# A change to a kernel

A Trainium2 kernel in raw Bass. Each change is traced through the code before it is run; then its result is given, and at the end why.

## The inputs

From the reference program:

~~~python
D_MODEL = 1024
BATCH = 1
SEQ = 1024
DEPTH = 2
CHUNK = 64
HEAD_DIM = 64
N_HEADS_A = 8
N_HEADS_B = 8
D_A = N_HEADS_A * HEAD_DIM
D_B = N_HEADS_B * HEAD_DIM
D_MIX = D_A + D_B
IN_COLS = 2 * D_A + 3 * D_B
GMLP_BLOCK = 128
ATT_LEFT_CHUNKS = 8
ATT_BAND = (ATT_LEFT_CHUNKS + 1) * CHUNK
REL_CLIP = 128
N_REL = 2 * REL_CLIP + 1
CONV_WIDTH = 31
D_CONV = D_MODEL
D_FF = ((-(-8 * D_MODEL // 3)) + 255) // 256 * 256
N_EVEN = (DEPTH + 1) // 2
N_ODD = DEPTH // 2
EPS = 1e-6
NEG_INF = -1e30
kernel_name = "hybrid_gmlp_relattn_conformerconv_encoder"
_drawn_inputs = setup_inputs
def setup_inputs(seed: int = 0) -> dict:
    key = jax.random.key(seed)
    ks = jax.random.split(key, 24)
    f32 = jnp.float32
    nrm = lambda k, shape, scale: jax.random.normal(k, shape, f32) * scale
    return {
        "x": nrm(ks[0], (BATCH, SEQ, D_MODEL), 1.0),
        "w_in": nrm(ks[1], (N_EVEN, D_MODEL, IN_COLS), D_MODEL ** -0.5),
        "w_out": nrm(ks[2], (N_EVEN, D_MIX, D_MODEL), D_MIX ** -0.5),
        "a_ln_g": 1.0 + nrm(ks[3], (N_EVEN, D_A), 0.05),
        "a_ln_b": nrm(ks[4], (N_EVEN, D_A), 0.02),
        "a_ws": nrm(ks[5], (N_EVEN, N_HEADS_A, GMLP_BLOCK, GMLP_BLOCK), GMLP_BLOCK ** -0.5),
        "a_bs": 1.0 + nrm(ks[6], (N_EVEN, N_HEADS_A, GMLP_BLOCK), 0.1),
        "b_rel": nrm(ks[7], (N_EVEN, N_HEADS_B, N_REL), 0.2),
        "c_w1": nrm(ks[8], (N_ODD, D_MODEL, 2 * D_CONV), D_MODEL ** -0.5),
        "c_b1": nrm(ks[9], (N_ODD, 2 * D_CONV), 0.02),
        "c_dw": nrm(ks[10], (N_ODD, CONV_WIDTH, D_CONV), CONV_WIDTH ** -0.5),
        "c_bdw": nrm(ks[11], (N_ODD, D_CONV), 0.02),
        "c_ln_g": 1.0 + nrm(ks[12], (N_ODD, D_CONV), 0.05),
        "c_ln_b": nrm(ks[13], (N_ODD, D_CONV), 0.02),
        "c_w2": nrm(ks[14], (N_ODD, D_CONV, D_MODEL), D_CONV ** -0.5),
        "c_b2": nrm(ks[15], (N_ODD, D_MODEL), 0.02),
        "g_mix": 1.0 + nrm(ks[16], (DEPTH, D_MODEL), 0.05),
        "g_ffn": 1.0 + nrm(ks[17], (DEPTH, D_MODEL), 0.05),
        "f_wg": nrm(ks[18], (DEPTH, D_MODEL, D_FF), D_MODEL ** -0.5),
        "f_wu": nrm(ks[19], (DEPTH, D_MODEL, D_FF), D_MODEL ** -0.5),
        "f_wd": nrm(ks[20], (DEPTH, D_FF, D_MODEL), D_FF ** -0.5),
        "g_final": 1.0 + nrm(ks[21], (D_MODEL,), 0.05),
    }
def setup_inputs(seed=0):
    import zlib
    import numpy as np
    out = dict(_drawn_inputs(seed))
    spreads = {}
    factors = {'a_ln_g': 2.973,
     'a_ln_b': 7.28,
     'b_rel': 4.524,
     'c_b1': 5.29,
     'c_bdw': 3.173,
     'c_ln_b': 6.085,
     'c_b2': 3.855,
     'c_ln_g': 2.754}
    for name, (base, spread) in spreads.items():
        noise = np.random.default_rng([zlib.crc32(name.encode()), seed]).standard_normal(out[name].shape)
        drawn = base * np.exp(spread * noise) if base else spread * noise
        out[name] = __import__('jax').numpy.asarray(drawn.astype(out[name].dtype))
    for name, factor in factors.items():
        out[name] = (out[name] * factor).astype(out[name].dtype)
    return out
~~~

## The kernel

This version passes the check below. Parts that the changes do not touch are left out, as marked.

~~~python
from contextlib import ExitStack
import concourse.bass as bass
from concourse import mybir
F32 = mybir.dt.float32
F32R = mybir.dt.float32r
ALU = mybir.AluOpType
ACT = mybir.ActivationFunctionType
AX = mybir.AxisListType
P = 128
T = 1024
D = 1024
NT = D // P
HALF = 512
HEADS = 8
HD = 64
D_FF = 2816
FT = D_FF // P
GROUPS = (8, 8, 6)
CONV_W = 31
PAD = CONV_W - 1
POOL_TAPS = (0, 8) + (10,) * (NT - 3) + (7,)
PE_TAPS = (0,) * (NT - 2) + (12, 10)
EPS = 1e-6
NEG = -1e30
QUAD = 4
PAIR = 2
BAND = 640
SKEW = 256
EXT = 384
PROBS = 4
UNITS = 16
AHEAD = 4
FILL = (4, 4, 4, 4, 4, 4, 3, 3, 2) + (0,) * 7
HALF_ENDS = (1, 3, 5, 8)
DMA_RING = 1024
SBUF_FREE = DMA_RING + 128
IN_CHUNKS = 20
PRE_CHUNKS = 14
COLS = {}
# ... lines 40 to 44 left out
N_COLS = _at
def build(nc, x, w_in, w_out, w_ws, b_bs, ln_g, ln_b, rel_ext, rel_far, per_channel, w_c1, w_c2, w_gu, w_dn, out):
    ctx = ExitStack()
    with ctx:
        K = 1024
        X0, PH, PL, RAW, WH, WL, RS, CON, ARENA = (SBUF_FREE + n for n in (
            0, 32 * K, 64 * K, 96 * K, 112 * K, 120 * K, 128 * K, 132 * K, 132 * K + 3328))
        QH, QL, TMP = ARENA, ARENA + 32 * K, ARENA + 64 * K
        def at(name, shape, offset, dt=F32):
            return nc.alloc_sbuf_tensor_at(name, shape, dt, offset=offset)
        xt = at("xt", [P, NT, T], X0)
        p_hi = at("p_hi", [P, NT, T], PH, F32R)
        p_lo = at("p_lo", [P, NT, T], PL, F32R)
        q_hi = at("q_hi", [P, NT, T], QH, F32R)
# ... lines 59 to 69 left out
        assert N_COLS * 4 <= 1536
        au = at("au", [P, 8, T], QH)
        vb_tok = at("vb_tok", [P, 8, 512], QH)
        vb = at("vb", [P, 4, T], QL)
# ... lines 74 to 83 left out
        k_next = at("k_next", [P, T], QL + 12 * K)
        yb = at("yb", [P, 3, T], QL)
        probs_t = at("probs_t", [P, BAND], TMP + 20 * K)
        skew_fix = at("skew_fix", [P, 2, SKEW], TMP + 8 * K)
# ... lines 88 to 102 left out
        ps = nc.alloc_psum_tensor("ps", [P, 8, HALF], F32)
        def pair(j):
            return ps[:, 2 * j:2 * j + 2, :].rearrange("p a n -> p (a n)")
        rel_rows = nc.dram_tensor("rel_rows", (P, HEADS * EXT), F32, kind="Internal").ap()
        def sem(name):
            return nc.alloc_semaphore(name)
# ... lines 109 to 119 left out
        ln_stats, ln_var_ready, ln_root, va_step = sem("ln_stats"), sem("ln_var_ready"), sem("ln_root"), sem("va_step")
        gates_done, gates_evacuated, ya_ready = sem("gates_done"), sem("gates_evacuated"), sem("ya_ready")
        mix_hi_ready, mix_ready, mix_last_ready = sem("mix_hi_ready"), sem("mix_ready"), sem("mix_last_ready")
        qk_fixed, v_fixed, skew_fixed, yb_taken = sem("qk_fixed"), sem("v_fixed"), sem("skew_fixed"), sem("yb_taken")
        half_done, half_taken = sem("half_done"), sem("half_taken")
        scores_done, near_biased, near_ready = sem("scores_done"), sem("near_biased"), sem("near_ready")
        shift_ready, exp_done, prob_step, probs_ready = sem("shift_ready"), sem("exp_done"), sem("prob_step"), sem("probs_ready")
        probs_turned, probs_t_ready, pv_done = sem("probs_turned"), sem("probs_t_ready"), sem("pv_done")
        yb_hi_ready, skew_masked, mask_set = sem("yb_hi_ready"), sem("skew_masked"), sem("mask_set")
        silu_done, product_ready, act_hi_ready, act_ready = sem("silu_done"), sem("product_ready"), sem("act_hi_ready"), sem("act_ready")
        sigmoid_done, tap_done, z_cleared = sem("sigmoid_done"), sem("tap_done"), sem("z_cleared")
# ... lines 131 to 137 left out
        def before(n, counts):
            return sum(counts[:n]) if type(n) is int else n * counts[2] + (sum(counts[:2]) - 2 * counts[2])
        def scaled_before(n):
            return before(n, POOL_TAPS)
        def folded_before(n):
            return before(n, [max(taps - 1, 0) for taps in POOL_TAPS])
        VE_TAPS = [CONV_W - a - b for a, b in zip(POOL_TAPS, PE_TAPS)]
        def taps_before(n):
            return before(n, [taps + 1 for taps in VE_TAPS])
        def conv_pairs(body, pe_like):
            body(0)
            with pe_like.Fori(1, NT // 2 - 1) as i:
                body(i)
            body(NT // 2 - 1)
        def keys(t):
            tiles = min(t + 1, 5)
            near = min(tiles, 2) * P
            return tiles, near, tiles * P - near
        START = 1
# ... lines 157 to 175 left out
        def _(sp):
            def load_pairs(c0, first, pairs, src):
                with sp.Fori(first, pairs) as r:
                    i = sp.snap(r)
                    for j in range(PAIR):
                        sp.wait_ge(w_lo_ready, i * PAIR + (c0 + j - 1))
                        s = src(i, j)
                        sp.dma_start(raw[:, j, 0:s.shape[-1]], s).then_inc(raw_loaded[j], 16)
# ... lines 184 to 197 left out
            sp.dma_start(rel_rows, bass.AP(tensor=rel_ext.tensor, offset=0, ap=[[0, P], [1, HEADS * EXT]])).then_inc(rel_spread, 16)
            load_pairs(0, 2, PRE_CHUNKS // PAIR, lambda i, j: w_in[i * PAIR + j])
            sp.wait_ge(rel_spread, 16)
            sp.wait_ge(gates_done, 4)
            sp.wait_ge(va_step, 24)
            sp.dma_start(skew[:, :, :], bass.AP(tensor=rel_rows.tensor, offset=P - 1, ap=[[HEADS * EXT - 1, P], [EXT, HEADS], [1, SKEW]])
                         ).then_inc(skew_loaded, 16)
            load_pairs(0, PRE_CHUNKS // PAIR, IN_CHUNKS // PAIR, lambda i, j: w_in[i * PAIR + j])
            load_pairs(c_out, 0, NT // PAIR, lambda i, j: w_out[i * PAIR + j])
            for layer in range(2):
# ... lines 208 to 218 left out
        def _(pool):
# ... lines 220 to 227 left out
            def low(c, s):
                pool.wait_ge(w_hi_ready, c + 1)
                pool.tensor_tensor(w_lo[:, s, :], raw[:, s, :], w_hi[:, s, :].bitcast(F32), ALU.subtract).then_inc(w_lo_ready, 1)
            def split_low(first, last):
                with pool.Fori(first, last) as i:
                    for j in range(PAIR):
                        low(i * PAIR + j, j)
            split_low(0, (IN_CHUNKS + 2) // PAIR)
            for n in range(NT - 1):
                pool.wait_ge(mix_hi_ready, n + 1)
                y = au[:, 4 + n, :] if n < 4 else yb[:, n - 4, :]
                pool.tensor_tensor(p_lo[:, n, :], y, p_hi[:, n, :].bitcast(F32), ALU.subtract).then_inc(mix_ready, 1)
            split_low((IN_CHUNKS + 2) // PAIR, (c_conv + 6) // PAIR)
            def conv_sums(i):
                for e in range(2):
                    n = i * 2 + e
                    peeled = type(n) is int
                    taps = POOL_TAPS[n + 1 if peeled and n + 1 < NT else 2]
                    acc = pool_sum[(e + 1) % 2]
                    splits = not peeled or n + 2 < NT - 0 and n < NT - 2
                    for k in range(1, taps if not (peeled and n + 1 >= NT) else 0):
                        if splits and k in (taps // 3, 2 * taps // 3):
                            low(n * 2 + (c_conv + 6 + (0 if k == taps // 3 else 1)), 0 if k == taps // 3 else 1)
                        if k == 1:
# ... lines 252 to 263 left out
            for n in range(1, NT, 2):
                pool.wait_ge(s_hi_ready, n + 1)
                pool.tensor_tensor(p_lo[:, n, :], silus[n % 4][:, :], p_hi[:, n, :].bitcast(F32), ALU.subtract).then_inc(s_odd_ready, 1)
            split_low((c_conv + 18) // PAIR, chunks // PAIR)
        @block.tensor
        def _(pe):
            def product(j, k, m_hi, m_lo, tiles, bank, halves=(0, 1)):
                hi, lo = (w[:, j % 2, k * P:(k + 1) * P] for w in (w_hi, w_lo))
                for n, (w, m) in enumerate(((hi, m_hi), (hi, m_lo), (lo, m_hi))):
                    for half in halves:
                        last = pe.matmul(ps[:, bank(half), :], w, m[:, k, half * HALF:(half + 1) * HALF],
                                         start=(k == 0 and n == 0), stop=(k == tiles - 1 and n == 2))
                return last
            def chunk(c, j, m_hi, m_lo, tiles, ready=None, free=None):
                pe.wait_ge(w_lo_ready, c + 1)
                if type(c) is not int or c >= QUAD:
                    pe.wait_ge(evacuated, c - 3)
                if free is not None:
                    pe.wait_ge(*free)
                for k in range(tiles):
                    if ready is not None:
                        pe.wait_ge(*ready(k))
                    last = product(j, k, m_hi, m_lo, tiles, lambda half: 2 * j + half)
                last.then_inc(gemm_done, 1)
            def quad(c, m_hi, m_lo, tiles, ready=None, free=None, stats=None):
                after = 1 if stats == 0 else 0
                for j in range(QUAD):
                    if j == 3 and stats is not None:
                        pe.wait_ge(root_ready, stats + 1)
                    chunk(c + j, j, m_hi, m_lo, tiles, ready if j == 0 else None, free(j) if free else None)
                    if j == after and stats is not None:
                        norm_stats(stats)
            def quads(c0, n, m_hi, m_lo, tiles, ready, stats=None):
                first = 0
                if stats is not None:
                    quad(c0, m_hi, m_lo, tiles, ready, stats=stats)
                    first = 1
                with pe.Fori(first, n) as i:
                    quad(i * QUAD + c0, m_hi, m_lo, tiles, ready)
            def norm_stats(k):
                pe.wait_ge(sum_added, 9 * (k + 1))
                for half in range(2):
                    last = pe.matmul(ps[:, 6 + half, :], ones[:, :], sumsq[:, half * HALF:(half + 1) * HALF], start=True, stop=True)
                last.then_inc(stats_done, 1)
            def h_of(k):
                return lambda t: (h_ready, NT * k + t + 1)
            def sum_columns(tile):
                for b in range(8):
                    last = pe.matmul(ps[:, 6, b:b + 1], tile[:, b * P:(b + 1) * P], ones[:, 0:1], start=True, stop=True)
                last.then_inc(column_sums, 1)
            def spread(r):
                for b in range(8):
                    pe.wait_ge(column_step, r * 9 + b + 2)
                    last = pe.matmul(ps[:, 4 + b // 4, (b % 4) * P:(b % 4 + 1) * P], ones[:, :], diagonals[:, b, :], start=True, stop=True)
                last.then_inc(rows_ready, 1)
            pe.sem_inc(pv_done, START)
            pe.sem_inc(probs_turned, PROBS)
            pe.wait_ge(consts_set, 1)
            quads(0, 2, p_hi, p_lo, NT, h_of(0), stats=0)
            pe.wait_ge(ident_set, 2)
            pe.wait_ge(gelu_done, 4)
            pe.wait_ge(evacuated, 8)
            for b in range(8):
                for m in range(4):
                    last = pe.transpose(ps[:, b, m * P:(m + 1) * P], au[:, m, b * P:(b + 1) * P], ident[:, :])
                last.then_inc(va_turned, 1)
            quad(8, p_hi, p_lo, NT, free=lambda j: (va_copied, 2 * j + 2))
            pe.wait_ge(va_step, 24)
            pe.wait_ge(ws_masked, 1)
            for m in range(4):
                pe.wait_ge(evacuated, 9 + m)
                for b in range(8):
                    for hh in range(2):
                        h = 2 * m + hh
                        last = pe.matmul(ps[64 * hh:64 * hh + 64, 2 * m + b // 4, (b % 4) * P:(b % 4 + 1) * P],
                                         va_tok[:, b, h * HD:(h + 1) * HD], ws[:, h, :], start=True, stop=True)
                last.then_inc(gates_done, 1)
            for j in range(2):
                chunk(12 + j, j, p_hi, p_lo, NT, free=(gates_evacuated, j + 1))
            for n, b in enumerate((4, 5, 6, 7, 0, 1, 2, 3)):
                if n == 0:
                    pe.wait_ge(gates_evacuated, 4)
                elif n >= 4:
                    pe.wait_ge(evacuated, 13 + b // 2)
                for m in range(4):
                    last = pe.transpose(ps[:, b, m * P:(m + 1) * P], vb[:, m, b * P:(b + 1) * P], ident[:, :])
                last.then_inc(vb_turned, 1)
            pe.wait_ge(mask_set, 2)
# ... lines 352 to 372 left out
            def turn(m, u):
                pe.wait_ge(probs_ready, m * UNITS + (u + 1))
                pe.wait_ge(probs_t_ready, START + m * UNITS + u)
                for k in range(keys(u // 2)[0]):
                    last = pe.transpose(ps[:, 4 + k // 4, (k % 4) * P:(k % 4 + 1) * P], probs[:, u % PROBS, k * P:(k + 1) * P], ident[:, :])
                last.then_inc(probs_turned, 1)
            def values(m, u, final):
                t, hh = u // 2, u % 2
                tiles = keys(t)[0]
# ... lines 382 to 385 left out
                if u == 6:
                    pe.wait_ge(v_fixed, m * 2 + 2)
                if hh == 0 and final and t >= 1:
                    pe.wait_ge(mix_last_ready, t)
                elif hh == 0:
                    pe.wait_ge(yb_taken, m * 8 + (t + 1))
                for k in range(tiles):
                    last = pe.matmul(ps[64 * hh:64 * hh + 64, 6, 0:P], v_fix[:, b0 + k, 64 * hh:64 * hh + 64],
                                     probs_t[:, k * P:(k + 1) * P], start=(k == 0), stop=(k == tiles - 1))
                last.then_inc(pv_done, 1)
            def heads(m, final):
                filled = 0
                for s in range(UNITS):
                    if not final:
                        for _ in range(FILL[s]):
                            n, k = filled // NT, filled % NT
                            j, half = n // 2, n % 2
                            if k == 0:
                                pe.wait_ge(half_taken, START + m * 4 + n)
                                pe.wait_ge(w_lo_ready, m * 2 + (PRE_CHUNKS + j + 1))
                            last = product(j, k, p_hi, p_lo, NT, lambda _: 7, (half,))
                            if k == NT - 1:
                                last.then_inc(half_done, 1)
                            filled += 1
                    values(m, s, final)
                    if s + 1 < UNITS:
                        turn(m, s + 1)
                    elif not final:
                        turn(m + 1, 0)
                    if s + AHEAD < UNITS:
                        scores(m, s + AHEAD)
                    elif not final:
                        scores(m + 1, s + AHEAD - UNITS)
            for u in range(AHEAD):
                scores(0, u)
            turn(0, 0)
            with pe.Fori(0, 3) as m:
                heads(m, False)
            heads(3, True)
            pe.sem_inc(gemm_done, IN_CHUNKS - PRE_CHUNKS)
            quad(c_out, p_hi, p_lo, NT, lambda k: (mix_last_ready, 8) if k == NT - 1 else (mix_ready, k + 1))
            quad(c_out + QUAD, p_hi, p_lo, NT)
            for layer in range(2):
                if layer == 1:
                    def conv_chunk(c, j, ready=None):
                        pe.wait_ge(w_lo_ready, c + 1)
                        pe.wait_ge(evacuated, c - 1)
                        for k in range(NT):
                            if ready is not None:
                                pe.wait_ge(*ready(k))
                            last = product(j, k, q_hi, q_lo, NT, lambda half: 2 * j + half)
                        last.then_inc(gemm_done, 1)
                    def conv_total(n, first=False, last=False):
                        pe.wait_ge(tap_done, START + taps_before(n + 1))
                        for half in range(2):
                            step = pe.matmul(ps[:, half, :], ones[:, :], y[:, n, half * HALF:(half + 1) * HALF], start=first, stop=last)
                        if last:
                            step.then_inc(cln_sums, 1)
# ... lines 444 to 448 left out
                    def conv_step(i):
                        for e in range(2):
                            n = i * 2 + e
                            peeled = type(n) is int
                            if not peeled or n + 2 < NT:
                                conv_chunk(n * 2 + (c_conv + 4), 0)
                            if not peeled or n + 2 < NT:
                                conv_chunk(n * 2 + (c_conv + 5), 1)
                    conv_pairs(conv_step, pe)
                    def conv_taps(n, into):
                        e, taps = n % 2, PE_TAPS[n]
                        pe.wait_ge(evacuated, c_conv + 2 * (NT - 1) + into + 1)
                        pe.wait_ge(z_ready, START + n + 1)
                        pe.wait_ge(diagonals_set, sum(PE_TAPS[:n + 1]))
                        for k in range(taps):
                            for half in range(2):
                                at_z = VE_TAPS[n] + k + half * HALF
                                last = pe.matmul(ps[:, 2 * into + half, :], tap_diagonals[e][:, k, :], z_pad[e][:, at_z:at_z + HALF],
                                                 start=(k == 0), stop=(k == taps - 1))
                        last.then_inc(pe_taps_done, 1)
# ... lines 469 to 476 left out
                    spread(0)
                    quads(c_proj, 2, p_hi, p_lo, NT, lambda k: ((s_even_ready, s_odd_ready)[k % 2], k // 2 + 1))
                done = FT * layer
                for n, (c_up, c_dn, g, f0) in enumerate(ffn_at[layer]):
                    norm = 1 + 2 * layer
                    quads(c_up, 2 * g // QUAD, q_hi, q_lo, NT, h_of(norm), stats=norm if n == 0 else None)
                    base = done + f0
                    quads(c_dn, 2, p_hi, p_lo, g, lambda k: (act_ready, START + base + k + 1))
            pe.wait_ge(sum_added, 9 * 5)
            sum_columns(sumsq[:, :])
            spread(1)
        @block.scalar
        def _(se):
            def apart():
                se.wait_ge(eps_set, 1)
            def split_ahead(c, j, read=None):
                s = j % PAIR
                if type(c) is int and c + 2 >= chunks:
                    return
                q = c + (2 - s)
                se.wait_ge(raw_loaded[s], q * 8 + 16)
                if type(c) is not int or c >= 0:
                    se.wait_ge(*(read or (gemm_done, c + 1)))
                se.activation(w_hi[:, s, :], raw[:, s, :], ACT.Copy).then_inc(w_hi_ready, 1)
            def quads(c0, n, work=None, tail=False):
                def body(i, c):
                    for j in range(QUAD):
                        split_ahead(c + j, j)
                        if work is not None:
                            work(i, j, c + j)
                with se.Fori(0, n - 1 if tail else n) as i:
                    body(i, i * QUAD + c0)
                if tail:
                    body(n - 1, (n - 1) * QUAD + c0)
            def prepare(k, n, gain, hi, split=True, square_too=True):
                if not square_too:
                    se.activation(hi[:, n, :], xt[:, n, :], ACT.Copy, scale=gain).then_inc(h_hi_ready, 1)
                    return
                se.wait_ge(sum_added, n + (9 * k + 1))
                if type(n) is not int:
                    apart()
                if split:
                    se.activation(hi[:, n, :], xt[:, n, :], ACT.Copy, scale=gain).then_inc(h_hi_ready, 1)
                se.activation(square[:, :], xt[:, n, :], ACT.Square).then_inc(squared, 1)
            def root_of_columns(r):
                se.wait_ge(column_sums, r + 1)
                se.activation(small[:, 32:40], ps[:, 6, 0:8], ACT.Sqrt, bias=eps, scale=1.0 / D).then_inc(column_root, 1)
            def root(k):
                se.wait_ge(stats_done, k + 1)
                se.activation(rstd[:, :], pair(3), ACT.Sqrt, bias=eps, scale=1.0 / D).then_inc(root_ready, 1)
            def gain(name, n):
                return chan[:, bass.ds(n + COLS[name], 1)]
            se.sem_inc(exp_done, START)
            se.sem_inc(probs_t_ready, START)
            split_ahead(-2, 0)
            se.wait_ge(chan_loaded, 16)
            for n in range(NT):
                se.wait_ge(x_loaded[n], 16)
                prepare(0, n, gain("g_mix", n), p_hi, square_too=False)
                if n == 3:
                    split_ahead(-1, 1)
            for n in range(NT):
                if n:
                    se.wait_ge(sum_added, n)
                se.activation((square, rstd)[n % 2][:, :], xt[:, n, :], ACT.Square).then_inc(squared, 1)
                if n == 4:
                    split_ahead(0, 0)
            se.wait_ge(sum_added, 9)
            se.wait_ge(eps_set, 1)
            root(0)
            split_ahead(1, 1)
            def gelu(i, j, c):
                se.wait_ge(evacuated, c + 1)
                tile = au[:, i * QUAD + j, :]
                apart()
                se.activation(tile, tile, ACT.Gelu_apprx_tanh).then_inc(gelu_done, 1)
            for j in range(QUAD):
                if j >= 2:
                    split_ahead(j, j)
                gelu(0, j, j)
            for j in range(QUAD):
                split_ahead(QUAD + j, j)
                gelu(1, j, QUAD + j)
            for b in range(8):
                se.wait_ge(va_turned, b + 1)
                se.activation(va_tok[:, b, :], ps[:, b, :], ACT.Copy).then_inc(va_copied, 1)
            se.wait_ge(ln_stats, 16)
            se.activation(small[:, 32:40], small[:, 16:32].rearrange("p (b s) -> p b s", s=2)[:, :, 1], ACT.Sqrt, bias=eps
                          ).then_inc(ln_root, 1)
            quads(8, 1)
            for j in range(2):
                split_ahead(12 + j, j)
            for n, b in enumerate((4, 5, 6, 7, 0, 1, 2, 3)):
                se.wait_ge(vb_turned, n + 1)
                se.activation(vb_tok[:, b, :], ps[:, b, :], ACT.Copy).then_inc(vb_copied, 1)
            def exps(m, u):
                tiles, near, farther = keys(u // 2)
                s = 40 + 8 * (u % 2)
                se.wait_ge(probs_turned, m * UNITS + (u + 1))
                se.wait_ge(shift_ready, m * UNITS + (u + 1))
                se.activation(probs[:, u % PROBS, 0:tiles * P], pair(u % 2)[:, HALF - farther:HALF + near], ACT.Exp,
                              bias=small[:, s + 2:s + 3], accum_out=small[:, s + 3:s + 4]).then_inc(exp_done, 1)
            def copy_turned(m, u):
                n = keys(u // 2)[0] * P
                se.wait_ge(probs_turned, m * UNITS + (u + 1 + PROBS))
                se.wait_ge(pv_done, START + m * UNITS + u)
                se.activation(probs_t[:, 0:n], pair(2)[:, 0:n], ACT.Copy).then_inc(probs_t_ready, 1)
            def y_high(t):
                se.wait_ge(pv_done, START + 3 * UNITS + (2 * t + 2))
                se.activation(p_hi[:, 7, t * P:(t + 1) * P], ps[:, 6, 0:P], ACT.Copy).then_inc(yb_hi_ready, 1)
            def heads(m, final):
                for s in range(UNITS):
                    if final and s % 2:
                        y_high(s // 2)
                    if s + 1 < UNITS:
                        copy_turned(m, s + 1)
                    elif not final:
                        copy_turned(m + 1, 0)
                    if s + AHEAD < UNITS:
                        exps(m, s + AHEAD)
                    elif not final:
                        exps(m + 1, s + AHEAD - UNITS)
                    if not final and s in (4, 9):
                        j = s // 9
                        split_ahead(m * 2 + (PRE_CHUNKS + j), j, (half_done, m * 4 + (2 * j + 2)))
                    if final and s % 2 and s // 2 < 7:
                        n = s // 2
                        se.wait_ge(ya_ready, 4)
                        se.wait_ge(half_done, 12)
                        se.wait_ge(yb_taken, START + 3 * 8)
                        se.activation(p_hi[:, n, :], au[:, 4 + n, :] if n < 4 else yb[:, n - 4, :], ACT.Copy).then_inc(mix_hi_ready, 1)
            for u in range(AHEAD):
                exps(0, u)
            copy_turned(0, 0)
            with se.Fori(0, 3) as m:
                heads(m, False)
            heads(3, True)
            def down(k, name, hi):
                def work(i, j, c):
                    se.wait_ge(evacuated, c + 1)
                    n = i * QUAD + j
                    prepare(k, n, gain(name, n + (8 if name == "g_mix" or k == 3 else 0)), hi, split=k < 4)
                return work
            quads(c_out, 2, down(1, "g_ffn", q_hi))
            for layer in range(2):
                if layer == 1:
                    root(2)
                    def sigmoid(n):
                        se.wait_ge(evacuated, n * 2 + (c_conv + 2))
                        se.wait_ge(z_ready, START + n)
                        if type(n) is not int:
                            apart()
                        se.activation(act[:, :], up[:, :], ACT.Sigmoid, bias=gain("c_b1", n + 8)).then_inc(sigmoid_done, 1)
                    def scale_taps(n, first, last, taps):
                        for k in range(first, last):
                            slot = scaled[k % 3]
                            if k == 0:
                                se.wait_ge(z_ready, START + n + 1)
                            if k < 3:
                                if type(n) is not int or n > 1:
                                    se.wait_ge(tap_folded, folded_before(n))
                            else:
                                se.wait_ge(tap_folded, folded_before(n) + (max(k - 4, 0) + 1))
                            if type(n) is not int:
                                apart()
                            weight = chan[:, bass.ds(n * CONV_W + (COLS["c_dw"] + CONV_W - taps + k), 1)]
                            at_z = CONV_W - taps + k
                            z = z_pad[scale_taps.parity][:, at_z:at_z + T]
                            if k == 0:
                                se.activation(slot[:, :], z, ACT.Identity, scale=weight, bias=gain("c_bdw", n)).then_inc(tap_scaled, 1)
                            else:
                                se.activation(slot[:, :], z, ACT.Copy, scale=weight).then_inc(tap_scaled, 1)
                    split_ahead(c_conv, 0)
                    for n in range(NT - 2, NT):
                        for k in range(PE_TAPS[n]):
                            tap = COLS["c_dw"] + n * CONV_W + VE_TAPS[n] + k
                            se.activation(tap_diagonals[n % 2][:, k, :], ident[:, :], ACT.Copy, scale=chan[:, tap:tap + 1]
                                          ).then_inc(diagonals_set, 1)
                    split_ahead(c_conv + 1, 1)
                    sigmoid(0)
                    split_ahead(c_conv + 2, 0)
                    split_ahead(c_conv + 3, 1)
                    sigmoid(1)
                    def conv_step(i):
                        for e in range(2):
                            n = i * 2 + e
                            peeled = type(n) is int
                            scale_taps.parity = (e + 1) % 2
                            more = not peeled or n + 2 < NT
                            if peeled and n + 1 >= NT:
                                continue
                            taps = POOL_TAPS[n + 1 if peeled else 2]
                            cuts = (0, taps // 3 + 1, 2 * taps // 3 + 1, taps)
                            for part in range(3):
                                scale_taps(n + 1, cuts[part], cuts[part + 1], taps)
                                if more and part < 2:
                                    split_ahead(n * 2 + (c_conv + 4 + part), part)
                            if more:
                                sigmoid(n + 2)
# ... lines 676 to 680 left out
                    for n in range(NT):
# ... lines 682 to 684 left out
                        se.wait_ge(cln_silu, n + 1)
                        se.activation(p_hi[:, n, :], buf[:, :], ACT.Copy).then_inc(s_hi_ready, 1)
                    quads(c_proj, 2, down(3, "g_ffn", q_hi))
                norm = 1 + 2 * layer
                root(norm)
                for n, (c_up, c_dn, g, f0) in enumerate(ffn_at[layer]):
                    base = FT * layer + f0
                    def inner(i, j, c):
                        f = i * 2 + (base + j // 2)
                        if j % 2 == 0:
                            se.wait_ge(evacuated, c + 1)
                            se.wait_ge(product_ready, START + f)
                            se.activation(act[:, :], gate[:, :], ACT.Silu).then_inc(silu_done, 1)
                        else:
                            se.wait_ge(product_ready, START + f + 1)
                            apart()
                            se.activation(p_hi[:, i * 2 + j // 2, :], up[:, :], ACT.Copy).then_inc(act_hi_ready, 1)
                    quads(c_up, 2 * g // QUAD, inner)
                    last = n == len(GROUPS) - 1
                    work = down(2 + 2 * layer, "g_mix", q_hi) if last else None
                    quads(c_dn, 2, work, tail=last and layer == 1)
            root_of_columns(1)
        @block.vector
        def _(ve):
            def evacuate(c, j, dst, factor=None):
                ve.wait_ge(gemm_done, c + 1)
                if factor is None:
                    ve.tensor_tensor(dst, pair(j), rstd[:, :], ALU.mult).then_inc(evacuated, 1)
                else:
                    ve.scalar_tensor_tensor(out=dst, in0=pair(j), scalar=factor, in1=rstd[:, :], op0=ALU.mult, op1=ALU.mult
                                            ).then_inc(evacuated, 1)
            def quads(c0, n, work):
                with ve.Fori(0, n) as i:
                    for j in range(QUAD):
                        work(i, j, i * QUAD + (c0 + j))
            def clear_sum(k):
                if k:
                    ve.wait_ge(stats_done, k)
                ve.memset(sumsq[:, :], 0.0).then_inc(sum_added, 1)
            def low_part(k, n, gain, hi, lo):
                ve.wait_ge(h_hi_ready, n + (NT * k + 1))
                ve.scalar_tensor_tensor(out=lo[:, n, :], in0=xt[:, n, :], scalar=gain, in1=hi[:, n, :].bitcast(F32),
                                        op0=ALU.mult, op1=ALU.subtract).then_inc(h_ready, 1)
            def add_square(k, n):
                ve.wait_ge(squared, n + (NT * k + 1))
                ve.wait_ge(sum_added, n + (9 * k + 1))
                added = rstd if k == 0 and n % 2 else square
                ve.tensor_tensor(sumsq[:, :], sumsq[:, :], added[:, :], ALU.add).then_inc(sum_added, 1)
            def invert(k):
                ve.wait_ge(root_ready, k + 1)
                ve.reciprocal(rstd[:, :], rstd[:, :]).then_inc(rstd_ready, 1)
                ve.wait_ge(rstd_ready, k + 1)
            def invert_columns(r):
                ve.wait_ge(column_root, r + 1)
                ve.reciprocal(small[:, 32:40], small[:, 32:40]).then_inc(column_step, 1)
                ve.wait_ge(column_step, r * 9 + 1)
                for b in range(8):
                    ve.tensor_scalar(diagonals[:, b, :], ident[:, :], small[:, 32 + b:33 + b], None, ALU.mult).then_inc(column_step, 1)
                ve.wait_ge(rows_ready, r + 1)
            def gain(name, n):
                return chan[:, bass.ds(n + COLS[name], 1)]
            for counted in (product_ready, act_ready, tap_done, z_ready):
                ve.sem_inc(counted, START)
            ve.sem_inc(yb_taken, START)
            ve.sem_inc(half_taken, START)
            ve.sem_inc(qk_fixed, 4)
            clear_sum(0)
            ve.wait_ge(chan_loaded, 16)
            for n in range(NT):
                ve.wait_ge(x_loaded[n], 16)
                low_part(0, n, gain("g_mix", n), p_hi, p_lo)
            for n in range(NT):
                add_square(0, n)
            ve.wait_ge(tables_loaded, 16 * 6)
            ve.memset(ws[64:P, :, 0:64], 0.0).then_inc(ws_masked, 1)
            invert(0)
            quads(0, 2, lambda i, j, c: evacuate(c, j, au[:, i * QUAD + j, :]))
            for b in range(8):
                ve.wait_ge(va_copied, b + 1)
# ... lines 764 to 782 left out
            for m in range(4):
# ... lines 784 to 789 left out
                ve.wait_ge(gelu_done, 8)
                ve.tensor_tensor(au[:, 4 + m, :], buf[:, :], au[:, 4 + m, :], ALU.mult).then_inc(ya_ready, 1)
            evacuate(12, 0, q_fix[:, :], float(HD) ** -0.5)
            ve.wait_ge(skew_loaded, 16)
# ... lines 794 to 815 left out
                    ve.wait_ge(near_biased, m * 4 + (u + 1))
                    ve.tensor_reduce(small[:, s + 1:s + 2], scored, AX.X, ALU.max).then_inc(near_ready, 1)
            def shift(m, u):
                s = 40 + 8 * (u % 2)
                ve.wait_ge(near_ready, m * UNITS + (u + 1))
                if u >= 4:
                    ve.tensor_scalar(small[:, s + 2:s + 3], small[:, s:s + 1], small[:, s + 1:s + 2], -1.0, ALU.max, ALU.mult
                                     ).then_inc(shift_ready, 1)
                else:
                    ve.tensor_scalar(small[:, s + 2:s + 3], small[:, s + 1:s + 2], -1.0, None, ALU.mult).then_inc(shift_ready, 1)
            def invert_sum(m, u):
                s = 40 + 8 * (u % 2)
                ve.wait_ge(exp_done, START + m * UNITS + (u + 1))
                ve.reciprocal(small[:, s + 4:s + 5], small[:, s + 3:s + 4]).then_inc(prob_step, 1)
            def normalise(m, u):
                s = 40 + 8 * (u % 2)
                n = keys(u // 2)[0] * P
                ve.wait_ge(prob_step, m * UNITS + (u + 1))
                ve.tensor_scalar(probs[:, u % PROBS, 0:n], probs[:, u % PROBS, 0:n], small[:, s + 4:s + 5], None, ALU.mult
                                 ).then_inc(probs_ready, 1)
            def softmax(m, u, more=True):
                at_m, at_u = (m, u) if u < UNITS else (m + 1, u - UNITS)
                before = (m, u - 1) if u - 1 < UNITS else (m + 1, u - 1 - UNITS)
                if more:
                    maxima(at_m, at_u)
                if u >= 1:
                    invert_sum(*before)
                if more:
                    shift(at_m, at_u)
                if u >= 1:
                    normalise(*before)
            def copy_v(m, first, last):
                ve.tensor_copy(v_fix[:, first:last, :], vb_tok[:, first:last, bass.ds(m * P, P)] if type(m) is not int else
                               vb_tok[:, first:last, m * P:(m + 1) * P]).then_inc(v_fixed, 1)
            def heads(m, final):
                for s in range(UNITS):
                    u = s + AHEAD
                    if s % 2:
                        t = s // 2
                        cols = slice(t * P, (t + 1) * P)
                        if final:
                            ve.wait_ge(yb_hi_ready, t + 1)
                            ve.tensor_tensor(p_lo[:, 7, cols], ps[:, 6, 0:P], p_hi[:, 7, cols].bitcast(F32), ALU.subtract
                                             ).then_inc(mix_last_ready, 1)
                        else:
                            ve.wait_ge(pv_done, START + m * UNITS + (s + 1))
                            ve.tensor_scalar(yb[:, m, cols], ps[:, 6, 0:P], 1.0, None, ALU.mult).then_inc(yb_taken, 1)
                    if not final and s in HALF_ENDS:
                        n = HALF_ENDS.index(s)
                        cols = slice(n % 2 * HALF, (n % 2 + 1) * HALF)
                        ve.wait_ge(half_done, m * 4 + (n + 1))
                        if n == 0:
                            ve.wait_ge(qk_fixed, m * 4 + 4)
                        if n < 2:
                            ve.scalar_tensor_tensor(out=q_next[:, cols], in0=ps[:, 7, :], scalar=float(HD) ** -0.5, in1=rstd[:, cols],
                                                    op0=ALU.mult, op1=ALU.mult).then_inc(half_taken, 1)
                        else:
                            ve.tensor_tensor(k_next[:, cols], ps[:, 7, :], rstd[:, cols], ALU.mult).then_inc(half_taken, 1)
                    if u <= UNITS or not final:
                        softmax(m, u, not final or u < UNITS)
                    if final:
                        continue
                    if s == 10:
                        ve.wait_ge(half_taken, START + m * 4 + 4)
                        ve.wait_ge(scores_done, m * UNITS + 14)
                        ve.tensor_copy(q_fix[:, 0:7 * P], q_next[:, 0:7 * P]).then_inc(qk_fixed, 1)
                        ve.tensor_copy(k_fix[:, 0:3 * P], k_next[:, 0:3 * P]).then_inc(qk_fixed, 1)
                    if s == 11:
                        ve.wait_ge(scores_done, m * UNITS + 16)
                        ve.tensor_copy(q_fix[:, 7 * P:T], q_next[:, 7 * P:T]).then_inc(qk_fixed, 1)
                        ve.tensor_copy(k_fix[:, 3 * P:T], k_next[:, 3 * P:T]).then_inc(qk_fixed, 1)
                        ve.wait_ge(near_ready, m * UNITS + 16)
                        ve.tensor_copy(skew_fix[:, :, :], skew[:, bass.ds(m * 2 + 2, 2), :]).then_inc(skew_fixed, 1)
                        ve.wait_ge(skew_fixed, m + 2)
                    if s == 14:
                        ve.wait_ge(pv_done, START + m * UNITS + 14)
                        copy_v(m + 1, 0, 3)
                    if s == 15:
                        ve.wait_ge(pv_done, START + m * UNITS + 16)
                        copy_v(m + 1, 3, 8)
            for u in range(AHEAD):
                softmax(0, u)
                if u == 1:
                    ve.wait_ge(vb_copied, 8)
                    copy_v(0, 0, 3)
                    copy_v(0, 3, 8)
            with ve.Fori(0, 3) as m:
                heads(m, False)
            heads(3, True)
            def down(k, name, bias=None):
                def work(i, j, c):
                    n = i * QUAD + j
                    ve.wait_ge(gemm_done, c + 1)
                    if bias is None:
                        ve.tensor_tensor(xt[:, n, :], pair(j), xt[:, n, :], ALU.add).then_inc(evacuated, 1)
                    else:
                        ve.scalar_tensor_tensor(out=xt[:, n, :], in0=pair(j), scalar=gain(bias, n), in1=xt[:, n, :],
                                                op0=ALU.add, op1=ALU.add).then_inc(evacuated, 1)
                    if k is not None:
                        ve.wait_ge(evacuated, c + 1)
                        if k < 4:
                            low_part(k, n, gain(name, n + (8 if name == "g_mix" or k == 3 else 0)), q_hi, q_lo)
                        add_square(k, n)
                return work
            ve.sem_inc(evacuated, IN_CHUNKS - PRE_CHUNKS)
            clear_sum(1)
            quads(c_out, 2, down(1, "g_ffn"))
            for layer in range(2):
                if layer == 1:
                    invert(2)
                    for z in z_pad:
                        ve.memset(z[:, 0:PAD], 0.0).then_inc(z_cleared, 1)
                    ve.wait_ge(z_cleared, 2)
                    def make_z(n, parity):
                        ve.wait_ge(sigmoid_done, n + 1)
                        ve.scalar_tensor_tensor(out=z_pad[parity][:, PAD:PAD + T], in0=gate[:, :], scalar=gain("c_b1", n), in1=act[:, :],
                                                op0=ALU.add, op1=ALU.mult).then_inc(z_ready, 1)
                    def take(n, j, again=True):
                        if j == 0 and (type(n) is not int or n > 0):
                            ve.wait_ge(z_ready, START + n)
                        evacuate(n * 2 + (c_conv + j), j, (gate, up)[j][:, :])
# ... lines 937 to 939 left out
                    def conv_step(i):
                        for e in range(2):
                            n = i * 2 + e
                            peeled = type(n) is int
                            first = peeled and n == 0
                            taps = VE_TAPS[n if peeled else 2]
                            done = START + taps_before(n)
                            ahead = {}
                            if first:
                                ahead = {6: lambda: take(1, 0), 15: lambda: (take(1, 1), make_z(1, 1)),
                                         20: lambda: take(2, 0), 29: lambda: take(2, 1)}
                            elif not peeled or n + 2 < NT:
                                ahead = {4: lambda: take(n + 2, 0), taps - 4: lambda: take(n + 2, 1)}
                            sums, z = (pair(2), pair(3)), z_pad[e]
                            for k in range(taps):
# ... lines 955 to 957 left out
                                if k == 0:
                                    ve.wait_ge(z_ready, START + n + 1)
                                if k == 0 and first:
                                    ve.tensor_scalar(total, taken, weight, gain("c_bdw", n), ALU.mult, ALU.add).then_inc(tap_done, 1)
                                elif k == 0:
                                    ve.wait_ge(tap_folded, folded_before(n + 1))
                                    ve.scalar_tensor_tensor(out=total, in0=taken, scalar=weight, in1=pool_sum[e][:, :], op0=ALU.mult,
                                                            op1=ALU.add).then_inc(tap_done, 1)
                                elif k == 1 and peeled and PE_TAPS[n]:
                                    ve.wait_ge(pe_taps_done, n - (NT - 3))
                                    ve.scalar_tensor_tensor(out=total, in0=taken, scalar=weight, in1=pair(e), op0=ALU.mult,
                                                            op1=ALU.add).then_inc(tap_done, 1)
                                elif k == 1:
                                    ve.tensor_scalar(total, taken, weight, None, ALU.mult).then_inc(tap_done, 1)
                                else:
                                    leaves = k % 2 and k + 2 >= taps
                                    ve.scalar_tensor_tensor(out=y[:, n, :] if leaves else total, in0=taken, scalar=weight, in1=total, op0=ALU.mult,
                                                            op1=ALU.add).then_inc(tap_done, 1)
# ... lines 976 to 996 left out
                    def conv_low(n):
                        ve.wait_ge(s_hi_ready, n + 1)
                        ve.tensor_tensor(p_lo[:, n, :], silus[n % 4][:, :], p_hi[:, n, :].bitcast(F32), ALU.subtract).then_inc(s_even_ready, 1)
                    for n in range(NT):
                        if n >= 3 and n % 2:
                            conv_low(n - 3)
                        if n >= 4 and n % 2:
                            ve.wait_ge(s_odd_ready, (n - 4) // 2 + 1)
                        elif n >= 4:
                            ve.wait_ge(s_even_ready, (n - 4) // 2 + 1)
                        ve.tensor_tensor(silus[n % 4][:, :], y[:, n, :], pair(2), ALU.mult).then_inc(cln_scaled, 1)
# ... lines 1008 to 1014 left out
                for n, (c_up, c_dn, g, f0) in enumerate(ffn_at[layer]):
                    base = FT * layer + f0
                    def inner(i, j, c):
# ... lines 1018 to 1027 left out
                        k = i * 2 + j // 2
                        ve.tensor_tensor(p_lo[:, k, :], up[:, :], p_hi[:, k, :].bitcast(F32), ALU.subtract).then_inc(act_ready, 1)
                    quads(c_up, 2 * g // QUAD, inner)
                    last = n == len(GROUPS) - 1
# ... lines 1032 to 1036 left out
def kernel(x, w_in, w_out, a_ln_g, a_ln_b, a_ws, a_bs, b_rel, c_w1, c_b1, c_dw, c_bdw, c_ln_g, c_ln_b, c_w2, c_b2,
# ... lines 1038 to 1042 left out
    def by_chunk(w):
        w = np.asarray(w)
        k, n = w.shape
        return w.reshape(k // P, P, n // P, P).transpose(2, 1, 0, 3).reshape(n // P, P, k)
    def by_partition(v):
        v = np.asarray(v)
        return v.reshape(-1, P).T
# ... lines 1050 to 1073 left out
    args = {k: nc.dram_tensor(f"in_{k}", v.shape, mb.dt.from_np(v.dtype), kind="ExternalInput").ap() for k, v in arrays.items()}
    args["out"] = nc.dram_tensor("out", (NT, P, T), mb.dt.float32, kind="ExternalOutput").ap()
# ... lines 1076 to 1079 left out
~~~

## The check

Each version is built for the chip and then run in the instruction-level simulator with its race detector on. The run must end, and the outputs must be finite and agree with the reference within bounds. A version can fail by a data race, a semaphore race, a deadlock, NaN or inf, wrong values, a read of memory that it has not written, or a refusal by the build. The simulator fills memory that was never written with NaN and refuses most reads of bytes that still belong to an earlier tile.

## Change 1, to the kernel above

~~~diff
--- before.py
+++ after.py
@@ -599,12 +599,6 @@
                     if not final and s in (4, 9):
                         j = s // 9
                         split_ahead(m * 2 + (PRE_CHUNKS + j), j, (half_done, m * 4 + (2 * j + 2)))
-                    if final and s % 2 and s // 2 < 7:
-                        n = s // 2
-                        se.wait_ge(ya_ready, 4)
-                        se.wait_ge(half_done, 12)
-                        se.wait_ge(yb_taken, START + 3 * 8)
-                        se.activation(p_hi[:, n, :], au[:, 4 + n, :] if n < 4 else yb[:, n - 4, :], ACT.Copy).then_inc(mix_hi_ready, 1)
             for u in range(AHEAD):
                 exps(0, u)
             copy_turned(0, 0)
@@ -873,6 +867,12 @@
                             ve.tensor_tensor(k_next[:, cols], ps[:, 7, :], rstd[:, cols], ALU.mult).then_inc(half_taken, 1)
                     if u <= UNITS or not final:
                         softmax(m, u, not final or u < UNITS)
+                    if final and s % 2 and s // 2 < 7:
+                        n = s // 2
+                        ve.wait_ge(half_done, 12)
+                        ve.wait_ge(ya_ready, 4)
+                        ve.wait_ge(yb_taken, START + 3 * 8)
+                        ve.tensor_copy(p_hi[:, n, :], au[:, 4 + n, :] if n < 4 else yb[:, n - 4, :]).then_inc(mix_hi_ready, 1)
                     if final:
                         continue
                     if s == 10:
~~~

### Trace

1. Diff, in order.
   - Hunk 1 removes from the scalar engine's `heads`, final pass only, the seven copies `p_hi[:, n, :]` from `au[:, 4+n, :]` (n<4) or `yb[:, n-4, :]` (n=4..6), with waits `ya_ready` 4, `half_done` 12, `yb_taken` 25 and increment `mix_hi_ready`.
   - Hunk 2 adds the same copies to the vector engine's `heads`, after `softmax`, as `ve.tensor_copy`, with the same three thresholds and the same increment.

2. Does the vector loop issue every copy? `if final and s % 2 and s // 2 < 7` stands before `if final: continue`. s=1 gives n=0, s=7 gives n=3 (`au[:, 7, :]`), s=13 gives n=6 (`yb[:, 2, :]`), and s=15 gives 7 and is skipped. That is seven increments. Pool waits for `n + 1` with n=0..6, maximum 7. The counts match, and one engine supplies them all.

3. Can the added waits hang? The vector engine already waited `half_done, m * 4 + (n + 1)` at m=2, n=3, which is 12. `yb_taken` starts at 1 and gets 8 increments in each of three passes, so 25, all earlier on this queue. `ya_ready` gets one increment for each of four m, also earlier. Nothing later on the vector queue is needed, so no cycle arises.

4. Are the sources complete? VectorE's pipeline does not make a same-engine read-after-write safe; the Trainium skill's page "VectorE: DVE Perf Modes" measures stale tails without a semaphore. `au[:, 4+m, :]` carries `ya_ready`, waited at 4. Every `yb` write carries `yb_taken`, waited at 25. Both sources have landed by the first copy.

5. Does the write to `p_hi` meet an earlier reader? In passes 0..2 the tensor engine reads tiles 0..7 of `p_hi` and `p_lo` in `product`. Four halves per pass end in `half_done`, total 12, and the copy waits for 12. The gemms before them precede on the tensor queue, where matmuls complete in order. The final pass runs no `product` until `quad(c_out, ...)`. The vector engine's own old reads of `p_hi` in `low_part` fed `h_ready`, which the early gemms waited for.

6. Does Pool still have its ordering? It waits `mix_hi_ready` n+1, reads `y` and `p_hi`, and writes `p_lo[:, n, :]`. Through the copy's waits it inherits `half_done` 12, so old `p_lo` reads are finished, and both source counts. The tensor engine then waits `(mix_ready, k + 1)` for k=0..6, which covers `p_hi` and `p_lo` of each tile. Tile 7 stays with `y_high` and `mix_last_ready`: a different index, untouched.

7. What did the scalar engine lose with its waits? `y_high(0)` stood before the removed waits already; it waits `pv_done` 1+48+2, an increment later on the tensor queue than all the half products. `split_ahead` at m=2, s=9 also waited for `half_done` 12.

8. `q_hi` shares address QH with `au`. Could the scalar write to `q_hi` in `prepare(1, ...)` now hit a vector copy still reading `au`? It waits `evacuated, c + 1`, incremented by the vector engine after `gemm_done`; that gemm waited for `mix_ready` 7, Pool waited for `mix_hi_ready` 7, and the copies carry it. The `q_lo` writes over `yb` at QL follow the same chain. Both aliases stay ordered.

9. Do vector neighbours conflict? `softmax` touches `probs`, `small`, `skew_fix` and PSUM; the next step reads `ps[:, 6, 0:P]` and tile 7. The copy touches other tiles. Its delay only postpones `probs_ready` and `mix_last_ready`, neither of which a copy waits for. The statistics chain on `small` keeps its own waits.

10. Is the operand legal, and is the value right? F32 SBUF to F32R SBUF, [128, 1024] on both sides, is an ordinary one-input copy; no PSUM and no second tensor is involved. The split needs a rounded high part. The vector engine already writes F32R outputs in `low_part`, and Pool subtracts whatever the high part holds. Whether a copy rounds exactly as an ACT Copy does, the Trainium skill does not say. The dtypes differ, so the copy is a conversion. This is the one residual doubt: an unrounded high part would make `p_lo` zero and lose precision.

11. Weighing: counts, waits, aliases and downstream chains all close. The riskiest new access is the vector write of `p_hi[:, n, :]`, closed against tensor reads by `ve.wait_ge(half_done, 12)`; the later overwrite of `au` closes through `mix_ready`. The conversion to F32R remains a small risk of wrong values or refusal. The forecast is a pass.

Verdict before the run: it passes the check (chance of passing: 86 in 100).

### Result

The version passed the check.

## Why change 1 passed

A near version failed with a data race:

~~~text
RaceCondition: Single-core race (core 0)
WRITE(p_hi_50) without proper synchronization with prior op WRITE(p_hi_50) which is DVE instruction #452, but this WRITE is only synchronized with DVE instructions through #450.
Prior Instruction I-9583 : DVE TensorCopy wait:S[yb_taken]>=25 out=[dt.float32r@p_hi_50_set:[[8192, 128], [1, 1024]]] in=[dt.float32@au_62_set+4096:[[8192, 128], [1, 1024]]]  update:S[mix_hi_ready]++1
Current Instruction I-7398 : ACT Activation wait:S[yb_taken]>=25 out=[dt.float32r@p_hi_50_set:[[8192, 128], [1, 1024]]] in=[dt.float32@au_62_set+4096:[[8192, 128], [1, 1024]], 0, 1, 0] func=ActivationFunctionType.Copy  update:S[mix_hi_ready]++1
~~~

From that version to this one:

~~~diff
--- before.py
+++ after.py
@@ -600,28 +600,4 @@
                         j = s // 9
                         split_ahead(m * 2 + (PRE_CHUNKS + j), j, (half_done, m * 4 + (2 * j + 2)))
-            def y_high(t):
-                se.wait_ge(pv_done, START + 3 * UNITS + (2 * t + 2))
-                se.activation(p_hi[:, 7, t * P:(t + 1) * P], ps[:, 6, 0:P], ACT.Copy).then_inc(yb_hi_ready, 1)
-            def heads(m, final):
-                for s in range(UNITS):
-                    if final and s % 2:
-                        y_high(s // 2)
-                    if s + 1 < UNITS:
-                        copy_turned(m, s + 1)
-                    elif not final:
-                        copy_turned(m + 1, 0)
-                    if s + AHEAD < UNITS:
-                        exps(m, s + AHEAD)
-                    elif not final:
-                        exps(m + 1, s + AHEAD - UNITS)
-                    if not final and s in (4, 9):
-                        j = s // 9
-                        split_ahead(m * 2 + (PRE_CHUNKS + j), j, (half_done, m * 4 + (2 * j + 2)))
-                    if final and s % 2 and s // 2 < 7:
-                        n = s // 2
-                        se.wait_ge(ya_ready, 4)
-                        se.wait_ge(half_done, 12)
-                        se.wait_ge(yb_taken, START + 3 * 8)
-                        se.activation(p_hi[:, n, :], au[:, 4 + n, :] if n < 4 else yb[:, n - 4, :], ACT.Copy).then_inc(mix_hi_ready, 1)
             for u in range(AHEAD):
                 exps(0, u)
~~~

The move holds because in the final pass of `heads` exactly one engine writes `p_hi[:, n, :]` for n=0..6. The scalar block is gone, and the vector copy takes over all three waits. `half_done` 12 puts it after every tensor read of the old `p_hi`: 3 passes of 4 halves. `ya_ready` 4 and `yb_taken` 25 cover the source writes, including the same-engine ones that the Trainium skill's Vector engine page says need a semaphore. Seven increments of `mix_hi_ready` release Pool, and Pool's `mix_ready` 7 reaches the tensor engine and, through `gemm_done` and `evacuated`, the later scalar writes to `q_hi` over `au`.

The near version shows what the removal prevents. Its scalar section held a second `def heads`, which replaced the first under Python's rules and still ended in the old copy. Both engines therefore wrote `p_hi`. The message names DVE TensorCopy I-9583 and ACT Activation I-7398, with the same `au_62_set+4096` source and the same wait `yb_taken>=25`. That wait orders each after the `yb` writes, but neither after the other: ACT was synchronised with DVE only through #450, while the copy is #452. Both also incremented `mix_hi_ready`, so Pool's count would have mixed two producers; the run stopped at the write pair.

The trace in hindsight. The forecast was right. Steps 2, 5 and 6 decided it: seven copies from one engine, `half_done` 12 before the overwrite, and `mix_hi_ready` carried on through `mix_ready`. Step 8 closed the later reuse of `au` and `yb`. On recount one statement is too narrow: step 9 says that the copy's delay only postpones `probs_ready` and `mix_last_ready`, but the copies at s=1 to s=9 also stand before later `shift` calls on the vector queue, so they postpone `shift_ready` too. This is harmless, since the copies wait only for `half_done`, `ya_ready` and `yb_taken`, all complete before the final pass. The result settles step 10's doubt in the simulator: the build accepts the F32 to F32R `tensor_copy`, and the values stay within bounds. How the chip rounds that copy was not run. Steps 5 and 9 lean partly on `scores`, `values` and `maxima`, of which some lines are left out.

To carry over. When a write moves from one engine to another, check that the old writer is really gone, later redefinitions of the same function included, and that the new writer takes over every wait; equal waits on a third event do not order two writers against each other.
